# A change to a kernel

A Trainium2 kernel in raw Bass. Each change is traced through the code before it is run; then its result is given, and at the end why.

## The inputs

From the reference program:

~~~python
D_MODEL = 1024
BATCH = 1
SEQ = 256
DEPTH = 2
GRID_W = 64
CTX_LEN = 256
D_INNER = 2 * D_MODEL
SSD_WIDTH = D_INNER // 2
SSD_HEAD_DIM = 64
SSD_HEADS = SSD_WIDTH // SSD_HEAD_DIM
SSD_GROUPS = 2
SSD_STATE = 128
SSD_TAPS = 5
SSD_CHUNK = 128
CONF_WIDTH = D_INNER // 4
CONF_TAPS = 31
SC_WIDTH = D_INNER // 4
SC_TAPS = 3
D_FF = 2816
N_MOD = 9
MACARON_WEIGHT = 0.5
EPS = 1e-6
GN = SSD_GROUPS * SSD_STATE
XBC_WIDTH = SSD_WIDTH + 2 * GN
SSD_IN = XBC_WIDTH + 2 * SSD_HEADS
IN_WIDTH = SSD_IN + SSD_WIDTH + 2 * CONF_WIDTH + 3 * SC_WIDTH
kernel_name = "hybrid_ssd_conformer_shortconv_dit_block"
_drawn_inputs = setup_inputs
def setup_inputs(seed: int = 0) -> dict:
    key = jax.random.key(seed)
    ks = iter(jax.random.split(key, 32))
    nrm = lambda shape, s: jax.random.normal(next(ks), shape, jnp.float32) * s
    L = DEPTH
    dt0 = jnp.exp(jax.random.uniform(next(ks), (L, 2, SSD_HEADS), jnp.float32, np.log(1e-3), np.log(1e-1)))
    return {
        'x': nrm((BATCH, SEQ, D_MODEL), 1.0),
        'c': nrm((BATCH, D_MODEL), 1.0),
        'ctx': nrm((BATCH, CTX_LEN, D_MODEL), 1.0),
        'c_ctx': nrm((D_MODEL,), 1.0),
        'w_mod': nrm((L, D_MODEL, N_MOD * D_MODEL), D_MODEL ** -0.5),
        'b_mod': nrm((L, N_MOD * D_MODEL), 0.02),
        'norm_pre': 1.0 + nrm((L, 3, D_MODEL), 0.05),
        'norm_post': 1.0 + nrm((L, 3, D_MODEL), 0.05),
        'ffn_w_gate': nrm((L, 2, D_MODEL, D_FF), D_MODEL ** -0.5),
        'ffn_w_up': nrm((L, 2, D_MODEL, D_FF), D_MODEL ** -0.5),
        'ffn_w_down': nrm((L, 2, D_FF, D_MODEL), D_FF ** -0.5),
        'w_in': nrm((L, D_MODEL, IN_WIDTH), D_MODEL ** -0.5),
        'ssd_conv_w': nrm((L, SSD_TAPS, XBC_WIDTH), SSD_TAPS ** -0.5),
        'ssd_conv_b': nrm((L, XBC_WIDTH), 0.02),
        'ssd_dt_bias': dt0 + jnp.log(-jnp.expm1(-dt0)),
        'ssd_a_log': jnp.log(jax.random.uniform(next(ks), (L, 2, SSD_HEADS), jnp.float32, 1.0, 16.0)),
        'ssd_d': 1.0 + nrm((L, SSD_HEADS), 0.1),
        'ssd_norm': 1.0 + nrm((L, SSD_WIDTH), 0.05),
        'conf_conv_w': nrm((L, CONF_TAPS, CONF_WIDTH), CONF_TAPS ** -0.5),
        'conf_conv_b': nrm((L, CONF_WIDTH), 0.02),
        'conf_ln_g': 1.0 + nrm((L, CONF_WIDTH), 0.05),
        'conf_ln_b': nrm((L, CONF_WIDTH), 0.02),
        'sc_conv_w': nrm((L, SC_TAPS, SC_WIDTH), SC_TAPS ** -0.5),
        'sc_conv_b': nrm((L, SC_WIDTH), 0.02),
        'w_out': nrm((L, D_INNER, D_MODEL), D_INNER ** -0.5),
    }
def setup_inputs(seed=0):
    import zlib
    import numpy as np
    out = dict(_drawn_inputs(seed))
    spreads = {}
    factors = {'ssd_conv_b': 7.398,
     'ssd_d': 6.263,
     'ssd_norm': 3.129,
     'conf_conv_b': 8.0,
     'conf_ln_g': 5.852,
     'conf_ln_b': 35.163,
     'sc_conv_b': 7.854,
     'ctx': 4.19}
    for name, (base, spread) in spreads.items():
        noise = np.random.default_rng([zlib.crc32(name.encode()), seed]).standard_normal(out[name].shape)
        drawn = base * np.exp(spread * noise) if base else spread * noise
        out[name] = jnp.asarray(drawn.astype(out[name].dtype))
    for name, factor in factors.items():
        out[name] = (out[name] * factor).astype(out[name].dtype)
    return out
~~~

## The kernel

This version passes the check below. Parts that the changes do not touch are left out, as marked.

~~~python
from contextlib import ExitStack
import concourse.bass as bass
from concourse import mybir
F32 = mybir.dt.float32
F32R = mybir.dt.float32r
ALU = mybir.AluOpType
ACT = mybir.ActivationFunctionType
P = 128
CTX = 256
TOK = 512
TT = TOK // P
GRID = 64
EPS = 1e-6
FULL = (0, TOK)
LATENT = (CTX, TOK - CTX)
class Signal:
    def __init__(self, sem):
        self.sem, self.base, self.count = sem, 0, 0
    def inc(self, n=1):
        self.count += n
        return self.sem
    def at(self, k):
        return k + self.base if not isinstance(k, int) or k > 0 else self.base
    def landed(self, k):
        return 16 * k + self.base
    def own(self, but=0):
        return self.count - but
# ... lines 28 to 34 left out
def r32(ap):
    return ap.bitcast(F32)
def panel_src(w, k0, kn, c0):
    return w[k0 * P:(k0 + kn) * P, bass.ds(c0, 2 * P)].rearrange("(k p) n -> p k n", p=P)
# ... lines 39 to 43 left out
    ins = K.nc.scalar.activation(K.wh[:, half, 0:kn, :], K.raw[:, slot, 0:kn, half * P:half * P + P],
                                 ACT.Copy)
# ... lines 46 to 48 left out
    ins = K.nc.vector.tensor_tensor(K.wl[:, half, 0:kn, :], K.raw[:, slot, 0:kn, half * P:half * P + P],
                                    r32(K.wh[:, half, 0:kn, :]), ALU.subtract)
    ins.then_inc(K.lo_done.inc(), 1)
def weight_hi_parts(K, act, panel_k, slot, half, nth):
    act.wait_ge(K.raw_full[slot].sem, K.raw_full[slot].landed(panel_k))
    act.wait_ge(K.half_done.sem, K.half_done.at(nth - 1))
    for done, k in ((K.hi_first, slice(0, 4)), (K.hi_done, slice(4, 8))):
        ins = K.nc.scalar.activation(K.wh[:, half, k, :], K.raw[:, slot, k, half * P:half * P + P], ACT.Copy)
        ins.then_inc(done.inc(), 1)
def weight_lo_pool(K, pool, slot, half, kn, nth):
    for high, count, done, k in ((K.hi_first, nth - 1, K.lo_first, slice(0, 4)), (K.hi_done, nth + 1, K.lo_pool, slice(4, 8))):
        pool.wait_ge(high.sem, high.at(count))
        ins = K.nc.gpsimd.tensor_tensor(K.wl[:, half, k, :], K.raw[:, slot, k, half * P:half * P + P],
                                        r32(K.wh[:, half, k, :]), ALU.subtract)
        ins.then_inc(done.inc(), 1)
def split_ahead_act(K, act, halves=(0, 1)):
    act.wait_ge(K.raw_full[0].sem, K.raw_full[0].own())
    act.wait_ge(K.half_done.sem, K.half_done.own())
    for half in halves:
        ins = K.nc.scalar.activation(K.wh[:, half, :, :], K.raw[:, 0, :, half * P:half * P + P], ACT.Copy)
        ins.then_inc(K.hi_done.inc(), 1)
def split_ahead_dve(K, dve, halves=(0, 1)):
    for half in halves:
        dve.wait_ge(K.hi_done.sem, K.hi_done.own(1 - half))
        ins = K.nc.vector.tensor_tensor(K.wl[:, half, :, :], K.raw[:, 0, :, half * P:half * P + P],
                                        r32(K.wh[:, half, :, :]), ALU.subtract)
        ins.then_inc(K.lo_done.inc(), 1)
def product_half(K, pe, bank, half, kn, xh, xl, tok, first, last, nth, ready=None, after_k=None, low=None,
                 done="half"):
# ... lines 78 to 87 left out
        ins = K.nc.tensor.matmul(bank[:, 0:tn], K.wl[:, half, k, :], h, start=False, stop=last and k == kn - 1)
# ... lines 89 to 92 left out
def product_first_pair(K, pe, banks, uh, ul, tok):
# ... lines 94 to 97 left out
    for step in range(8 + behind):
        for half, k in ((0, step), (1, step - behind)):
# ... lines 100 to 103 left out
            K.nc.tensor.matmul(bank[:, 0:tn], K.wh[:, half, k, :], h, start=k == 0, stop=False)
            K.nc.tensor.matmul(bank[:, 0:tn], K.wh[:, half, k, :], l, start=False, stop=False)
# ... lines 106 to 114 stand in the diff
    if panel == first and group:
        pe.wait_ge(K.mod_row.sem, K.mod_row.at(group))
    n = panel - first
    row, region = 2 * (n % GROUP_ROWS), n // GROUP_ROWS
    for k in range(8):
        tile = COL * (k % 4)
        cond = K.cond[:, COL - 2 + COL * k - row:2 * COL - 2 + COL * k - row]
        out = K.bank[4][tile:tile + COL, region * 2 * P:(region + 1) * 2 * P]
        ins = K.nc.tensor.matmul(out, cond, raw[:, k, :], start=n == 0 and k < 4, stop=True, skip_group_check=True)
    ins.then_inc(K.mod_mm.inc(), 1)
def mod_rows_dve(K, dve, panel, panels, group):
    dve.wait_ge(K.mod_mm.sem, K.mod_mm.at(panel + 1))
# ... lines 127 to 139 stand in the diff
        turned = K.bank[bank][:, region * 2 * COL:(region + 1) * 2 * COL].rearrange("p (t j s) -> p t j s", t=2, s=2)[:, :, 0:n, :]
        f = q + 2 * region * GROUP_ROWS
        out = K.mod[:, layer, f:f + 2 * n, :].rearrange("p (j t) s -> p t j s", t=2)
        bias = K.par[:, layer, 0, f:f + 2 * n].rearrange("p (j t) -> p t j", t=2)
        for t in range(2):
            ins = K.nc.vector.tensor_tensor(out[:, t], turned[:, t], bias[:, t].unsqueeze(2).to_broadcast([P, n, 2]), ALU.add)
    ins.then_inc(K.mod_evac.inc(), 1)
# ... lines 147 to 149 left out
        ins = K.nc.tensor.matmul(K.bank[5 - s][:, t:t + 1], src[:, a + t * P:a + t * P + P], K.ones[:, 0:1],
                                 start=first and t == 0, stop=last, skip_group_check=True)
    ins.then_inc(K.stat_done[s].inc(), 1)
def pair_sums_dve(K, dve, squares, tok, i, nth):
    a, b = squares[:, 2 * i, 0:tok[1]], squares[:, 2 * i + 1, 0:tok[1]]
    dve.wait_ge(K.square_ready[0].sem, K.square_ready[0].at(8 * nth + 2 * i + 2))
    K.nc.vector.tensor_tensor(a, a, b, ALU.add).then_inc(K.pair_ready[0].inc(), 1)
# ... lines 157 to 163 left out
    ins = K.nc.scalar.activation(K.ms[:, 2 * s:2 * s + n], K.bank[5 - s][:, 0:n], ACT.Sqrt, scale=1.0 / width, bias=K.eps[:, 0:1])
# ... lines 165 to 171 left out
def rstd_pe(K, pe, tn, nth, s, bank_tokens=TOK):
    pe.wait_ge(K.rstd_ready[s].sem, K.rstd_ready[s].at(nth))
    for t in range(tn // P):
        bank, at = K.bank[6 + s + t * P // bank_tokens], t * P % bank_tokens
        ins = K.nc.tensor.matmul(bank[:, at:at + P], K.rstd[:, 2 * s + t:2 * s + t + 1].to_broadcast([P, P]), K.ident[:, :],
                                 start=True, stop=True)
# ... lines 178 to 180 left out
def prenorm_act(K, act, layer, which, tok, un_buf, uh):
    t0 = tok[0]
    for j in range(8):
        un = un_buf[:, j % 2, :]
        act.wait_ge(K.un_ready.sem, K.un_ready.at(j + 1))
        for s, a in streams(tok):
            ins = K.nc.scalar.activation(uh[:, j, t0 + a:t0 + a + CTX], un[:, a:a + CTX], ACT.Identity,
                                         bias=K.mod[:, layer, 24 * which + j, s:s + 1])
        ins.then_inc(K.uh_ready.inc(), 1)
def pre_gain_dve(K, dve, layer, which):
    nc = K.nc
    scale = K.mod[:, layer, 8 * (3 * which + 1):8 * (3 * which + 2), :]
    dve.wait_ge(K.mod_evac.sem, K.mod_evac.own())
    nc.vector.tensor_scalar(K.gain[:, :, :], scale, 1.0, None, ALU.add).then_inc(K.dve_step.inc(), 1)
    dve.wait_ge(K.dve_step.sem, K.dve_step.own())
    g = K.par[:, layer, 0, 72 + 8 * which:80 + 8 * which].unsqueeze(2).to_broadcast([P, 8, 2])
    nc.vector.tensor_tensor(K.gain[:, :, :], K.gain[:, :, :], g, ALU.mult).then_inc(K.dve_step.inc(), 1)
def prenorm_dve(K, dve, layer, which, tok, un_buf, uh, ul):
    t0 = tok[0]
    nc = K.nc
    def normed(j):
        dve.wait_ge(K.ul_ready.sem, K.ul_ready.own())
# ... lines 203 to 216 left out
def post_gain_dve(K, dve, layer, which, weight):
# ... lines 218 to 221 left out
    dve.wait_ge(K.dve_step.sem, K.dve_step.own())
    g = K.par[:, layer, 0, 96 + 8 * which:104 + 8 * which].unsqueeze(2).to_broadcast([P, 8, 2])
    nc.vector.tensor_tensor(K.pgain[:, :, :], K.pgain[:, :, :], g, ALU.mult).then_inc(K.pgain_ready.inc(), 1)
def post_tile_act(K, act, bank, j, tok, y, part=None, added=0):
# ... lines 226 to 232 left out
        ins = K.nc.scalar.activation(y[:, j, a:a + CTX], bank[:, a - a0:a - a0 + CTX], ACT.Copy, scale=K.pgain[:, j, s:s + 1])
    ins.then_inc(K.y_ready.inc(), 1)
def post_tile_dve(K, dve, at, ready, added):
# ... lines 236 to 239 left out
    total, more = K.sq[:, 0, a:a + n], K.sq[:, 1, a:a + n]
    K.nc.vector.tensor_tensor(total, total, more, ALU.add).then_inc(K.sq_added.inc(), 1)
POOL_TILES = (0, 1, 3, 4, 6)
OWN_TILES = (2, 5, 7)
SQUARE_ORDER = (0, 2, 1, 3, 5, 4, 6, 7)
def residual_tile_dve(K, dve, i, s, a, j, tok, y):
    t0 = tok[0] + a
    own = y[:, j, a:a + CTX]
    if j in POOL_TILES:
        K.nc.vector.tensor_tensor(own, own, K.bank[6 + s][:, 0:CTX], ALU.mult).then_inc(K.yr_ready.inc(), 1)
        return
    n = OWN_TILES.index(j)
    part = K.bank[2 - 2 * i + n // 2][:, n % 2 * CTX:n % 2 * CTX + CTX]
    K.nc.vector.tensor_tensor(part, own, K.bank[6 + s][:, 0:CTX], ALU.mult).then_inc(K.yb_ready.inc(), 1)
    dve.wait_ge(K.yb_ready.sem, K.yb_ready.at(3 * i + n + 1))
    ins = K.nc.vector.tensor_tensor(K.res[:, j, t0:t0 + CTX], K.res[:, j, t0:t0 + CTX], part, ALU.add)
# ... lines 256 to 269 left out
    ins = K.nc.scalar.activation(y[:, j, a:a + CTX], K.res[:, j, t0:t0 + CTX], ACT.Square)
    ins.then_inc(K.square_ready[s].inc(), 1)
def warm_pe(K, n, bank=4):
    for _ in range(n):
        K.nc.tensor.matmul(K.bank[bank][:, 0:2 * P], K.ident[:, :], K.tri[:, :, :].rearrange("p d n -> p (d n)"), start=True, stop=True)
class OutProduct:
    def __init__(self, K, w, parts, order, xh, xl, tok, xtok, y, halves, panels, before, next_norm, gain, mods=0,
                 mod_h=0, mod_layer=0, mod_q=0):
        self.K, self.w, self.parts, self.xh, self.xl, self.tok, self.xtok, self.y = K, w, parts, xh, xl, tok, xtok, y
        self.order = order
        self.halves, self.panels = halves, panels
        self.streams = streams(tok)
        self.sums = [before.get(s, (0, 0, 0))[0] for s in range(2)]
        self.norms = [before.get(s, (0, 0, 0))[1] for s in range(2)]
        self.squares = [before.get(s, (0, 0, 0))[2] for s in range(2)]
# ... lines 285 to 290 stand in the diff
        self.last = [p == max(q for q in range(len(order)) if order[q][0] == order[p][0]) for p in range(len(order))]
    def src(self, p):
        pair, part = self.order[p]
        return panel_src(self.w, self.kstart[part], self.parts[part], 2 * P * pair), self.parts[part]
# ... lines 295 to 302 stand in the diff
                src, kn = following[p + 2 - self.n_panels]
# ... lines 304 to 306 left out
            load_panel(K, sp, p % 2, src, kn)
    def pe(self, pe, bank_free, before, ready):
        K, n = self.K, 0
        ends = self.streams[-1]
        def part(half, i, nth, first, last, after_k=None):
# ... lines 312 to 314 left out
            k0, kn = self.kstart[part_no], self.parts[part_no]
# ... lines 316 to 318 left out
        for p, (pair, part_no) in enumerate(self.order):
            k0 = self.kstart[part_no]
            for half in range(2):
                j = 2 * pair + half
                if pair < 3:
# ... lines 324 to 328 left out
                    product_half(K, pe, K.bank[2 * (pair % 2) + half], half, self.parts[part_no], lambda k: self.xh(k0 + k),
                                 lambda k: self.xl(k0 + k), self.xtok, self.first[p], self.last[p], self.halves + n,
                                 ready.get(n))
# ... lines 332 to 346 stand in the diff
            part(half, 0, nth + half, False, True)
        if len(self.streams) == 2:
            def sums_after(k):
                if k == 4:
                    self.sums_pe(pe, 0)
# ... lines 352 to 356 left out
            if self.mods:
                pe.wait_ge(K.mod_evac.sem, K.mod_evac.own())
# ... lines 359 to 375 left out
        K, (s, a) = self.K, self.streams[i]
# ... lines 377 to 382 left out
        K, (s, a) = self.K, self.streams[i]
# ... lines 384 to 386 left out
    def act(self, act, skip=0):
        K = self.K
        for n in range(2 * self.n_panels + 2):
# ... lines 390 to 396 stand in the diff
                act.wait_ge(K.half_done.sem, K.half_done.at(self.halves + n - 1))
                post_tile_act(K, act, K.bank[2 * (j // 2 % 2) + j % 2], j, self.tok, self.y, None, j - 1 if j >= 2 else 0)
        def tile(i, half):
            last_stream = i == len(self.streams) - 1
            done, count = (K.half_done, self.halves + 2 * self.n_panels - 1 + half) if last_stream else (K.part_done, 1 + half)
            act.wait_ge(done.sem, done.at(count))
# ... lines 403 to 432 left out
    def dve(self, dve, skip=0):
        K = self.K
        for n in range(2 * self.n_panels + 2):
            p, half = n // 2, n % 2
            if skip <= n < 2 * self.n_panels:
                weight_lo(K, dve, p % 2, half, self.parts[self.order[p][1]], self.halves + n)
# ... lines 439 to 456 stand in the diff
            s = self.streams[i][0]
            rstd_dve(K, dve, CTX, self.norms[s] + norm, s)
        def residual(i, begin, end):
            s, a = self.streams[i]
            if begin == 0:
# ... lines 462 to 465 left out
        def pair(i, n):
            s, a = self.streams[i]
            dve.wait_ge(K.square_ready[s].sem, K.square_ready[s].at(self.squares[s] + 2 * n + 2))
            total, more = (self.y[:, j, a:a + CTX] for j in SQUARE_ORDER[2 * n:2 * n + 2])
            K.nc.vector.tensor_tensor(total, total, more, ALU.add).then_inc(K.pair_ready[s].inc(), 1)
# ... lines 471 to 502 left out
def feed_forward(K, layer, which, tok, mod_layer, mod_q, mods_loop, mods_down, following, next_norm):
# ... lines 504 to 506 left out
    w_mod = K.w_mod[mod_layer] if mod_layer is not None else None
    t0, tn = tok
    FT = K.d_ff // P
    pairs = FT // 2
# ... lines 511 to 517 stand in the diff
            hf = under.enter_context(nc.sbuf_tensor("hf" + tag, [P, FT, tn], F32))
        hl = mem.enter_context(nc.sbuf_tensor("hl" + tag, [P, FT, tn], F32R))
        with ExitStack() as up_mem:
# ... lines 521 to 527 stand in the diff
                         lambda dve: post_gain_dve(K, dve, layer, which, 0.5), mods_down, 4 * pairs if mods_loop else 0, mod_layer,
                         mod_q + (4 * pairs if mods_loop else 0))
        store = None if next_norm else Store(K, mem)
        block = mem.enter_context(nc.Block(no_gpsimd_drain=True))
        @block.sync
        def _(sp):
# ... lines 534 to 549 stand in the diff
            out.sp(sp, following)
            if store:
                store.sp(sp)
        @block.tensor
        def _(pe):
            def trip(i, first):
                for half in range(4):
                    if half % 2 == 0:
                        pe.wait_ge((K.silu_done, K.prod_done)[half // 2].sem, (K.silu_done, K.prod_done)[half // 2].at(2 * i))
# ... lines 559 to 570 stand in the diff
                if late and i == 4:
                    late.pe(pe)
            def bank_free(pair):
                read = (K.silu_done, K.prod_done)[pair]
                pe.wait_ge(read.sem, read.at(FT))
            def hidden_there(n):
                if n in (0, 4):
                    pe.wait_ge(K.hl_done.sem, K.hl_done.at(16 if n == 0 else FT))
            out.pe(pe, bank_free, hidden_there, {})
            if store:
# ... lines 581 to 586 stand in the diff
            prenorm_act(K, act, layer, which, tok, sil, uh)
            def hidden_hi(f):
                act.wait_ge(K.prod_done.sem, K.prod_done.at(f + 1))
                ins = nc.scalar.activation(hh[:, f, :], hf[:, f, :], ACT.Copy)
                ins.then_inc(K.hh_done.inc(), 1)
# ... lines 592 to 621 left out
        def _(dve):
            prenorm_dve(K, dve, layer, which, tok, sil, uh, ul)
            def product(i, j):
                dve.wait_ge(K.silu_done.sem, K.silu_done.at(2 * i + j + 1))
# ... lines 626 to 648 stand in the diff
                trip(i, False, False)
                if late and i == 5:
# ... lines 651 to 657 stand in the diff
class ScanPlan:
    def __init__(self, last):
        self.seqs = (0, 1)
        self.with_y = {0: not last, 1: True}
        self.states = {0: [(0, 0), (1, 0), (1, 1), (0, 1)], 1: [(0, 0), (1, 1)]}
        self.lo_on_dve = tuple(range(SCAN_AT + 1, SCAN_AT + 9))
# ... lines 664 to 668 left out
    def low_parts(self, K, n):
        if n < 2 or n in self.lo_on_dve:
            return self.low_there(K, n), None
        count = n + 1 - len([i for i in range(n + 1) if i < 2 or i in self.lo_on_dve])
        return (K.lo_first.sem, K.lo_first.at(count)), (K.lo_pool.sem, K.lo_pool.at(count))
    def unit(self, n):
# ... lines 675 to 678 left out
        steps, at = [], 0
# ... lines 680 to 686 left out
    def prev(seq, c, d):
        first = c == 0 if d == 0 else c == 1
# ... lines 689 to 705 left out
NH = len(HALVES)
# ... lines 707 to 726 left out
def mix_in(K, M, layer, last, following):
    nc = K.nc
    plan = ScanPlan(last)
    part = LATENT if last else FULL
    p0, pn = part
    steps_per_half = 2 if last else 4
    with ExitStack() as mem:
        def sb(name, shape, dt=F32):
            return mem.enter_context(nc.sbuf_tensor(f"{name}_{layer}", shape, dt))
# ... lines 736 to 741 left out
        with ExitStack() as early:
            def sb_early(name, shape, dt=F32):
                return early.enter_context(nc.sbuf_tensor(f"{name}_{layer}", shape, dt))
# ... lines 745 to 767 left out
        cum_rows = nc.dram_tensor(f"cum_rows_{layer}", [P, P], F32).ap()
# ... lines 769 to 771 left out
        par = K.par[:, layer]
# ... lines 773 to 1310 left out
HEADS, HD, GH = 16, 64, 8
MIX_ORDER = [(0, 1), (1, 1), (0, 0), (1, 0), (2, 0), (2, 1), (3, 0), (3, 1)]
def mix_out(K, M, layer, last, following):
# ... lines 1314 to 1316 left out
    with ExitStack() as mem:
        def sb(name, shape, dt=F32):
            return mem.enter_context(nc.sbuf_tensor(f"{name}_{layer}", shape, dt))
# ... lines 1320 to 1359 left out
        def _(dve):
            def normed(j):
                z = M.xbc[:, j, t0:t0 + tn]
                nc.vector.tensor_tensor(z, z, K.bank[6][:, 0:tn], ALU.mult).then_inc(K.yn_ready.inc(), 1)
# ... lines 1364 to 1386 left out
def mixer(K, layer, last, following):
    nc = K.nc
    M = Kern()
    with ExitStack() as mem:
        def sb(name, shape, dt=F32):
            return mem.enter_context(nc.sbuf_tensor(f"{name}_{layer}", shape, dt))
# ... lines 1393 to 1398 left out
PACKS = 3
def param_rows(K, layer):
    I = K.inputs
    rows = lambda ap: ap.rearrange("(a p) -> a p", p=P)
    return [
# ... lines 1404 to 1410 left out
        (2, 76, rows(I["conf_ln_g"][layer])),
        (2, 80, rows(I["conf_ln_b"][layer])),
        (2, 84, I["sc_conv_w"][layer].rearrange("k (a p) -> (k a) p", p=P)),
        (2, 96, rows(I["sc_conv_b"][layer])),
        (2, 100, rows(I["ssd_norm"][layer])),
# ... lines 1416 to 1424 stand in the diff
        for pack, row, src in param_rows(K, 1):
            sp.dma_start(self.pr[row:row + src.shape[0], pack, :], src).then_inc(K.params_late.inc(16), 16)
        for layer in range(K.layers):
            row = I["ssd_d"][layer].rearrange("(o h) -> o h", o=1).to_broadcast([P, 16])
            sp.dma_start(K.dload[:, layer, :], row).then_inc(K.small_in.inc(16), 16)
            for src, dst in ((I["ssd_dt_bias"], K.dtb), (I["ssd_a_log"], K.alog)):
                row = src[layer].rearrange("(o d) h -> o (d h)", o=1).to_broadcast([P, 32])
                sp.dma_start(dst[:, layer, :], row).then_inc(K.small_in.inc(16), 16)
    def pe(self, pe):
        K = self.K
        pe.wait_ge(K.params_late.sem, K.params_late.at(16 * len(param_rows(K, 1))))
        for n, rows in enumerate(PACK_ROWS):
            ins = K.nc.tensor.transpose(K.bank[5 + n][:, 0:rows], self.pr[0:rows, n, :], K.ident[0:rows, 0:rows])
        ins.then_inc(K.turn.inc(), 1)
    def act(self, act):
        K = self.K
        act.wait_ge(K.turn.sem, K.turn.at(1))
        for n, rows in enumerate(PACK_ROWS):
            ins = K.nc.scalar.activation(K.par[:, 1, n, 0:rows], K.bank[5 + n][:, 0:rows], ACT.Copy)
        ins.then_inc(K.turned.inc(), 1)
    def dve(self, dve):
        K = self.K
        dve.wait_ge(K.small_in.sem, K.small_in.at(16 * 3 * K.layers))
        for half in range(2):
            h = slice(64 * half, 64 * half + 64)
            d = K.dload[h, :, :].rearrange("p l (j two) -> p l two j", two=2)[:, :, half, :]
            K.nc.vector.tensor_copy(K.dskip[h, :, :], d).then_inc(K.small_seen.inc(), 1)
def opening(K, following):
    nc, I = K.nc, K.inputs
    L = K.layers
    with ExitStack() as mem:
        xt = mem.enter_context(nc.sbuf_tensor("xt", [P, TT, 8 * P], F32))
        pr = mem.enter_context(nc.sbuf_tensor("pr", [P, PACKS, P], F32))
        cr = mem.enter_context(nc.sbuf_tensor("cr", [16, P], F32))
        stage = mem.enter_context(nc.sbuf_tensor("stage", [P, 8, 8, 2 * P], F32))
        K.rows = mem.enter_context(nc.sbuf_tensor("mod_rows", [P, 4 * P], F32))
        block = mem.enter_context(nc.Block(no_gpsimd_drain=True))
# ... lines 1462 to 1464 left out
        def _(sp):
            sp.dma_start(cr[0:8, :], I["c_ctx"].rearrange("(a p) -> a p", p=P)).then_inc(K.cond_in.inc(16), 16)
            sp.dma_start(cr[8:16, :], I["c"][0].rearrange("(a p) -> a p", p=P)).then_inc(K.cond_in.inc(16), 16)
            for n in range(8):
                if n == 6:
                    load_panel(K, sp, 0, *following[0])
                src = panel_src(K.w_mod[0], 0, 8, 2 * P * n)
                sp.dma_start(stage[:, n, :, :], src).then_inc(K.stage_full[n].inc(16), 16)
            load_panel(K, sp, 1, *following[1])
        @block.gpsimd
        def _(pool):
            def select(out, pattern, base, mult, op, fill, after):
                pool.wait_ge(K.const_step.sem, after)
                return nc.gpsimd.affine_select(out=out, in_=out, compare_op=op, fill=fill, base=base,
                                               pattern=pattern, channel_multiplier=mult)
            nc.gpsimd.memset(K.ones[:, :], 1.0).then_inc(K.const_step.inc(), 1)
            nc.gpsimd.memset(K.ident[:, :], 0.0).then_inc(K.const_step.inc(), 1)
            nc.gpsimd.memset(K.tri[:, 0, :], 1.0).then_inc(K.const_step.inc(), 1)
            nc.gpsimd.memset(K.tri[:, 1, :], 1.0).then_inc(K.const_step.inc(), 1)
# ... lines 1484 to 1489 stand in the diff
            select(K.fold[:, :], [[-1, COL]], 0, 1, ALU.not_equal, 1.0, n).then_inc(K.fold_step.inc(), 1)
            for tile in range(1, 4):
                pool.wait_ge(K.fold_step.sem, K.fold_step.at(tile))
                nc.gpsimd.affine_select(out=K.fold[:, :], in_=K.fold[:, :], compare_op=ALU.not_equal, fill=1.0, base=-COL * tile,
                                        pattern=[[-1, COL]], channel_multiplier=1).then_inc(K.fold_step.inc(), 1)
            for d, (step, mult) in enumerate((([[1, P]], -1), (line, 1))):
                select(K.tri[:, d, :], step, 0, mult, ALU.is_ge, 0.0, n).then_inc(K.const_step.inc(), 1)
        @block.tensor
        def _(pe):
            def params():
# ... lines 1500 to 1502 left out
                for n in range(PACKS):
                    rows = PACK_ROWS[n]
                    ins = nc.tensor.transpose(K.bank[n][:, 0:rows], pr[0:rows, n, :], K.ident[0:rows, 0:rows])
                    ins.then_inc(K.turn.inc(), 1)
            def mods(first, end):
# ... lines 1508 to 1514 stand in the diff
            mods(0, 2)
# ... lines 1516 to 1537 left out
        def _(act):
            def params():
                for n in range(PACKS):
                    rows = PACK_ROWS[n]
                    act.wait_ge(K.turn.sem, K.turn.at(10 + n))
                    ins = nc.scalar.activation(K.par[:, 0, n, 0:rows], K.bank[n][:, 0:rows], ACT.Copy)
                    ins.then_inc(K.turned.inc(), 1)
            for t in range(TT):
                act.dma_start(xt[:, t, :], x_tiles[t]).then_inc(K.x_in.inc(16), 16)
# ... lines 1547 to 1553 stand in the diff
                act.wait_ge(K.turn.sem, K.turn.at(2 + j))
                nc.scalar.activation(K.res[:, j, :], K.bank[j % 4][:, :], ACT.Copy).then_inc(K.res_tail.inc(), 1)
# ... lines 1556 to 1565 left out
        def _(dve):
# ... lines 1567 to 1578 left out
            dve.wait_ge(K.turned.sem, K.turned.at(PACKS))
# ... lines 1580 to 1582 left out
class Store:
    BANKS = (0, 1, 5, 6)
    def __init__(self, K, mem):
        self.K = K
        self.ot = mem.enter_context(K.nc.sbuf_tensor("ot", [P, 2, 8 * P], F32))
    def pe(self, pe):
        K = self.K
# ... lines 1590 to 1596 left out
    def act(self, act):
        K = self.K
        for n in range(4):
# ... lines 1600 to 1602 left out
            ins.then_inc(K.turned.inc(), 1)
    def sp(self, sp):
        K = self.K
        for n in range(4):
            half = slice(n // 2 * 4 * P, (n // 2 + 1) * 4 * P)
# ... lines 1608 to 1614 stand in the diff
    K.layers = inputs["w_mod"].shape[0]
    K.d_ff = inputs["ffn_w_gate"].shape[3]
    K.w_mod, K.w_gate, K.w_up, K.w_down = (inputs[n] for n in ("w_mod", "ffn_w_gate", "ffn_w_up", "ffn_w_down"))
    K.w_in, K.w_out = inputs["w_in"], inputs["w_out"]
    assert inputs["w_mod"].shape[1] == 8 * P and K.d_ff % (2 * P) == 0 and 16 * P < K.d_ff <= 24 * P
    L = K.layers
    with ExitStack() as ctx:
        def sb(name, shape, dt=F32):
            return ctx.enter_context(nc.sbuf_tensor(name, shape, dt))
        K.signals = []
        def signal(name):
            K.signals.append(Signal(ctx.enter_context(nc.semaphore(name))))
            return K.signals[-1]
        K.a_exp = signal("a_exp")
        K.act_read = signal("act_read")
        K.act_step = signal("act_step")
        K.b_ready = signal("b_ready")
        K.b_turned = signal("b_turned")
        K.cb_mm = signal("cb_mm")
        K.cb_ready = signal("cb_ready")
        K.cent_ready = signal("cent_ready")
        K.cond_in = signal("cond_in")
        K.cond_ready = signal("cond_ready")
        K.const_step = signal("const_step")
        K.conv_done = signal("conv_done")
        K.cum_read = signal("cum_read")
        K.cum_ready = signal("cum_ready")
        K.decay_ready = signal("decay_ready")
        K.cumt_mm = signal("cumt_mm")
        K.cumt_out = signal("cumt_out")
        K.cumt_saved = signal("cumt_saved")
        K.decay_in = [signal(f"decay_in{n}") for n in range(DECAYS)]
        K.dt_abs = signal("dt_abs")
        K.dt_exp = signal("dt_exp")
        K.dt_ln = signal("dt_ln")
        K.dt_out = signal("dt_out")
        K.dt_mm = signal("dt_mm")
        K.dt_rows = signal("dt_rows")
        K.dt_raw = signal("dt_raw")
        K.dt_ready = signal("dt_ready")
        K.dt_u = signal("dt_u")
        K.dtw_hi = signal("dtw_hi")
        K.dtw_in = signal("dtw_in")
        K.dtw_ready = signal("dtw_ready")
        K.dve_read = signal("dve_read")
        K.dve_step = signal("dve_step")
        K.e_ready = signal("e_ready")
        K.g_ready = signal("g_ready")
        K.half_done = signal("half_done")
        K.hh_done = signal("hh_done")
        K.hi_done = signal("hi_done")
        K.hi_first = signal("hi_first")
        K.lo_first = signal("lo_first")
        K.hl_done = signal("hl_done")
        K.ln_ready = signal("ln_ready")
        K.lo_pool = signal("lo_pool")
        K.lo_done = signal("lo_done")
        K.m_ready = signal("m_ready")
        K.mean_ready = signal("mean_ready")
        K.mod_evac = signal("mod_evac")
        K.fold_step = signal("fold_step")
# ... lines 1676 to 1681 stand in the diff
        K.pads_zero = signal("pads_zero")
        K.part_done = signal("part_done")
        K.params_in = signal("params_in")
        K.params_late = signal("params_late")
        K.pgain_ready = signal("pgain_ready")
        K.prod_done = signal("prod_done")
        K.rb_ready = [signal(f"rb_ready{s}") for s in range(2)]
        K.res_ready = signal("res_ready")
        K.res_tail = signal("res_tail")
        K.yr_ready = signal("yr_ready")
        K.yb_ready = signal("yb_ready")
        K.square_ready = [signal(f"square_ready{s}") for s in range(2)]
# ... lines 1694 to 1719 left out
        K.xh_ready = signal("xh_ready")
# ... lines 1721 to 1733 stand in the diff
        K.tri = sb("tri", [P, 2, P])
# ... lines 1735 to 1737 left out
        sb("filler", [P, FILLER])
# ... lines 1739 to 1770 left out
~~~

## The check

Each version is built for the chip and then run in the instruction-level simulator with its race detector on. The run must end, and the outputs must be finite and agree with the reference within bounds. A version can fail by a data race, a semaphore race, a deadlock, NaN or inf, wrong values, a read of memory that it has not written, or a refusal by the build. The simulator fills memory that was never written with NaN and refuses most reads of bytes that still belong to an earlier tile. The race detector takes semaphore waits and drains, with what follows from them, as order. Queue order serves between TensorE's matmuls and transposes, except in the row-tile case below; on another engine it does not order a compute instruction's write after an earlier compute instruction's read, whatever the distance. It also counts as data races, when nothing orders them, two engines on one PSUM bank and 32-partition quadrant, reads included; two matmuls from different row tiles of one tiling mode into one bank and quadrant; and two Pool instructions in which different Q7 cores both read or both write the same 16 partitions, the cores being counted from each operand's start partition. A wait on an engine's compute instruction covers its earlier compute instructions. Most reads of SBUF or PSUM bytes last written under another tensor's name are refused, padding included.

## Change 1, to the kernel above

~~~diff
--- before.py
+++ after.py
@@ -106,9 +106,62 @@
             ins = K.nc.tensor.matmul(bank[:, 0:tn], K.wl[:, half, k, :], h, start=False, stop=k == 7)
             if k == 7:
                 ins.then_inc(K.half_done.inc(), 1)
-def load_mod(K, sp, w_mod, q, panel):
-    sp.wait_ge(K.mod_mm.sem, K.mod_mm.at(panel - 1))
-    sp.dma_start(K.raw_mod[:, panel % 2], panel_src(w_mod, 0, 8, P * q)).then_inc(K.mod_full[panel % 2].inc(16), 16)
+MOD_TILES = 4
+CHUNK_K = 2
+CHUNKS_PER_SET = 8 // CHUNK_K
+CHUNK_STEPS = 2 * CHUNK_K
+MOD_SLOTS = 3
+def load_mod(K, sp, w_mod, q, chunk):
+    k0, c0 = chunk % CHUNKS_PER_SET * CHUNK_K, P * (q + chunk // CHUNKS_PER_SET * MOD_TILES)
+    src = w_mod[k0 * P:(k0 + CHUNK_K) * P, bass.ds(c0, MOD_TILES * P)].rearrange("(k p) n -> p k n", p=P)
+    sp.wait_ge(K.mod_step.sem, K.mod_step.at(CHUNK_STEPS * (chunk - MOD_SLOTS + 1)))
+    sp.dma_start(K.raw_mod[:, chunk % MOD_SLOTS], src).then_inc(K.mod_full[chunk % MOD_SLOTS].inc(16), 16)
+def mod_weigh_dve(K, dve, chunk, first, sums):
+    n, part = (chunk - first) // CHUNKS_PER_SET, chunk % CHUNKS_PER_SET
+    full = K.mod_full[chunk % MOD_SLOTS]
+    dve.wait_ge(full.sem, full.landed(chunk // MOD_SLOTS + 1))
+    if part == 0:
+        dve.wait_ge(K.mod_mm.sem, K.mod_mm.at(sums + n // 2))
+    for kk in range(CHUNK_K):
+        k = part * CHUNK_K + kk
+        for s in range(2):
+            total, w = K.mod_acc[:, n % 2, s, :], K.raw_mod[:, chunk % MOD_SLOTS, kk, :]
+            c = K.cond[:, COL - 2 + COL * k + s:COL - 1 + COL * k + s]
+            if k == 0:
+                ins = K.nc.vector.tensor_scalar(total, w, c, None, ALU.mult)
+            else:
+                dve.wait_ge(K.mod_step.sem, K.mod_step.own(1))
+                ins = K.nc.vector.scalar_tensor_tensor(total, w, c, total, ALU.mult, ALU.add)
+            ins.then_inc(K.mod_step.inc(), 1)
+def mod_sum_pe(K, pe, n, count, first, group):
+    if group and n == 0:
+        pe.wait_ge(K.mod_row.sem, K.mod_row.at(group))
+    sets = min(2, count - n)
+    pe.wait_ge(K.mod_step.sem, K.mod_step.at(CHUNK_STEPS * (first + CHUNKS_PER_SET * (n + sets))))
+    for i in range(sets):
+        for s in range(2):
+            tile, row = COL * (2 * i + s), 2 * (n + i) + s
+            ins = K.nc.tensor.matmul(K.bank[4][tile:tile + COL, :], K.unit[:, COL - 1 - row:2 * COL - 1 - row], K.mod_acc[:, i, s, :],
+                                     start=n == 0, stop=True, skip_group_check=True)
+    ins.then_inc(K.mod_mm.inc(), 1)
+def mod_set_rows_dve(K, dve, sums, group):
+    dve.wait_ge(K.mod_mm.sem, K.mod_mm.at(sums))
+    dve.wait_ge(K.mod_fold.sem, K.mod_fold.at(group))
+    K.nc.vector.tensor_copy(K.rows[:, :], K.bank[4][:, :]).then_inc(K.mod_row.inc(), 1)
+def mod_set_turn_pe(K, pe, group):
+    pe.wait_ge(K.mod_row.sem, K.mod_row.at(group + 1))
+    pe.wait_ge(K.mod_evac.sem, K.mod_evac.at(group))
+    for t in range(MOD_TILES):
+        ins = K.nc.tensor.matmul(K.bank[7][:, t * COL:t * COL + COL], K.rows[:, t * P:t * P + P], K.fold[:, :], start=True, stop=True)
+    ins.then_inc(K.mod_fold.inc(), 1)
+def mod_set_out_dve(K, dve, layer, q, sets, group):
+    dve.wait_ge(K.mod_fold.sem, K.mod_fold.at(group + 1))
+    turned = K.bank[7][:, 0:MOD_TILES * COL].rearrange("p (t j s) -> p t j s", t=MOD_TILES, s=2)[:, :, 0:sets, :]
+    out = K.mod[:, layer, q:q + MOD_TILES * sets, :].rearrange("p (j t) s -> p t j s", t=MOD_TILES)
+    bias = K.par[:, layer, 0, q:q + MOD_TILES * sets].rearrange("p (j t) -> p t j", t=MOD_TILES)
+    for t in range(MOD_TILES):
+        ins = K.nc.vector.tensor_tensor(out[:, t], turned[:, t], bias[:, t].unsqueeze(2).to_broadcast([P, sets, 2]), ALU.add)
+    ins.then_inc(K.mod_evac.inc(), 1)
 COL = 32
 GROUP_ROWS = COL // 2
 def mod_mm(K, pe, raw, panel, group, first):
@@ -127,13 +180,13 @@
     dve.wait_ge(K.mod_fold.sem, K.mod_fold.at(group))
     cols = 2 * P * -(-panels // GROUP_ROWS)
     K.nc.vector.tensor_copy(K.rows[:, 0:cols], K.bank[4][:, 0:cols]).then_inc(K.mod_row.inc(), 1)
-def mod_turn_pe(K, pe, panels, group, bank=7):
+def mod_turn_pe(K, pe, panels, group, bank):
     pe.wait_ge(K.mod_row.sem, K.mod_row.at(group + 1))
     pe.wait_ge(K.mod_evac.sem, K.mod_evac.at(group))
     for t in range(2 * -(-panels // GROUP_ROWS)):
         ins = K.nc.tensor.matmul(K.bank[bank][:, t * COL:t * COL + COL], K.rows[:, t * P:t * P + P], K.fold[:, :], start=True, stop=True)
     ins.then_inc(K.mod_fold.inc(), 1)
-def mod_out_dve(K, dve, layer, q, panels, group, bank=7):
+def mod_out_dve(K, dve, layer, q, panels, group, bank):
     dve.wait_ge(K.mod_fold.sem, K.mod_fold.at(group + 1))
     for region in range(-(-panels // GROUP_ROWS)):
         n = min(panels - region * GROUP_ROWS, GROUP_ROWS)
@@ -285,6 +338,8 @@
         self.mods, self.mod_h, self.mod_layer, self.mod_q = mods, mod_h, mod_layer, mod_q
         self.next_norm, self.norm_follows, self.gain = next_norm, bool(next_norm), gain
         self.mod_group = 1 if mod_h else 0
+        self.mod_sets, self.loop_sets = mods // MOD_TILES, mod_h // MOD_TILES
+        self.loop_sums = (self.loop_sets + 1) // 2
         self.kstart = [sum(parts[:n]) for n in range(len(parts))]
         self.n_panels = len(order)
         self.first = [p == min(q for q in range(len(order)) if order[q][0] == order[p][0]) for p in range(len(order))]
@@ -295,8 +350,9 @@
     def sp(self, sp, following):
         K = self.K
         for p in range(self.n_panels):
-            if p < self.mods // 2:
-                load_mod(K, sp, K.w_mod[self.mod_layer], self.mod_q + 2 * p, self.mod_h // 2 + p)
+            for c in (2 * p + 1, 2 * p + 2):
+                if MOD_SLOTS - 1 - self.mod_h < c < self.mods:
+                    load_mod(K, sp, K.w_mod[self.mod_layer], self.mod_q - self.mod_h, self.mod_h + c)
             if p + 2 < self.n_panels:
                 src, kn = self.src(p + 2)
             elif p + 2 - self.n_panels < len(following):
@@ -332,15 +388,14 @@
                 elif not self.last[p]:
                     for i in range(len(self.streams)):
                         part(half, i, self.halves + n, self.first[p], False)
-                h = self.mod_h + n
-                if half and n < self.mods:
-                    full = K.mod_full[h // 2 % 2]
-                    pe.wait_ge(full.sem, full.landed(h // 4 + 1))
-                    mod_mm(K, pe, K.raw_mod[:, h // 2 % 2], h // 2, self.mod_group, self.mod_h // 2)
-                if n == 0 and self.mod_group:
-                    mod_turn_pe(K, pe, self.mod_h // 2, 0)
+                if n == 0 and self.loop_sets % 2:
+                    mod_sum_pe(K, pe, self.loop_sets - 1, self.loop_sets, 0, 0)
+                if n == 1 and self.mod_group:
+                    mod_set_turn_pe(K, pe, 0)
+                if n < self.mods and (n % 8 == 7 or n == self.mods - 1):
+                    mod_sum_pe(K, pe, n // 8 * 2, self.mod_sets, self.mod_h, self.mod_group)
                 if self.mods and n == self.mods + 1:
-                    mod_turn_pe(K, pe, self.mods // 2, self.mod_group)
+                    mod_set_turn_pe(K, pe, self.mod_group)
                 n += 1
         nth = self.halves + n - 2
         for half in range(2):
@@ -390,7 +445,7 @@
             p, half = n // 2, n % 2
             if skip <= n < 2 * self.n_panels:
                 weight_hi(K, act, self.panels + p // 2, p % 2, half, self.parts[self.order[p][1]], self.halves + n)
-            if n == 2:
+            if n == 6:
                 act.wait_ge(K.pgain_ready.sem, K.pgain_ready.at(1))
             if n >= 2 and self.last[p - 1] and self.order[p - 1][0] < 3:
                 j = 2 * self.order[p - 1][0] + half
@@ -439,18 +494,20 @@
             if n >= 2 and self.last[p - 1] and 0 < self.order[p - 1][0] * 2 + half < 6:
                 j = 2 * self.order[p - 1][0] + half
                 post_tile_dve(K, dve, (0, self.tok[1]), j + 1, j - 1)
-            if n == 0 and self.mod_group:
-                mod_rows_dve(K, dve, self.mod_h // 2 - 1, self.mod_h // 2, 0)
-            if n == 1:
+            if n == 1 and self.mod_group:
+                mod_set_rows_dve(K, dve, self.loop_sums, 0)
+            if n < self.mods:
+                mod_weigh_dve(K, dve, self.mod_h + n, self.mod_h, self.loop_sums)
+            if n == 2:
                 if self.mod_group:
-                    mod_out_dve(K, dve, self.mod_layer, self.mod_q - self.mod_h, self.mod_h // 2, 0)
+                    mod_set_out_dve(K, dve, self.mod_layer, self.mod_q - self.mod_h, self.loop_sets, 0)
                 self.gain(dve)
-            if n == 2 and self.next_norm:
+            if n == 3 and self.next_norm:
                 pre_gain_dve(K, dve, *self.next_norm)
             if self.mods and n == self.mods + 1:
-                mod_rows_dve(K, dve, (self.mod_h + self.mods) // 2 - 1, self.mods // 2, self.mod_group)
+                mod_set_rows_dve(K, dve, self.loop_sums + (self.mod_sets + 1) // 2, self.mod_group)
         if self.mods:
-            mod_out_dve(K, dve, self.mod_layer, self.mod_q, self.mods // 2, self.mod_group)
+            mod_set_out_dve(K, dve, self.mod_layer, self.mod_q, self.mod_sets, self.mod_group)
         def tile_squares(i, half):
             post_tile_dve(K, dve, (self.streams[i][1], CTX), 7 + 2 * i + half, 5 + (half and 1 + 2 * i))
         def factors(i, norm):
@@ -511,7 +568,8 @@
     with ExitStack() as mem:
         tag = f"{layer}{which}"
         if mods_loop or mods_down:
-            K.raw_mod = mem.enter_context(nc.sbuf_tensor("raw_mod" + tag, [P, 2, 8, 2 * P], F32))
+            K.raw_mod = mem.enter_context(nc.sbuf_tensor("raw_mod" + tag, [P, MOD_SLOTS, CHUNK_K, MOD_TILES * P], F32))
+            K.mod_acc = mem.enter_context(nc.sbuf_tensor("mod_acc" + tag, [P, 2, 2, MOD_TILES * P], F32))
             K.rows = mem.enter_context(nc.sbuf_tensor("mod_rows" + tag, [P, 4 * P], F32))
         hh = mem.enter_context(nc.sbuf_tensor("hh" + tag, [P, FT, tn], F32R))
         with ExitStack() as under:
@@ -521,7 +579,7 @@
             uh = up_mem.enter_context(nc.sbuf_tensor("uh" + tag, [P, 8, TOK], F32R))
             ul = up_mem.enter_context(nc.sbuf_tensor("ul" + tag, [P, 8, TOK], F32R))
             sil = up_mem.enter_context(nc.sbuf_tensor("sil" + tag, [P, 2, TOK], F32))
-            late = LateParams(K, up_mem) if (layer, which) == (0, 0) else None
+            late = LateParams(K) if (layer, which) == (0, 0) else None
         y = mem.enter_context(nc.sbuf_tensor("y" + tag, [P, 8, TOK], F32))
         out = OutProduct(K, w_down, (8, 8, FT - 16), [(pair, part) for pair in range(4) for part in ((0, 1, 2) if pair < 3 else (2, 0, 1))], lambda k: hh[:, k, :], lambda k: hl[:, k, :], tok, (0, tn), y,
                          4 * pairs, pairs, {}, next_norm,
@@ -534,16 +592,18 @@
             def next_panels(i, gate, up):
                 sp.wait_ge(K.lo_done.sem, K.lo_done.at(4 * i + 2))
                 load_panel(K, sp, 0, *gate)
-                if mods_loop:
-                    load_mod(K, sp, w_mod, mod_q + 4 * i + 2, 2 * i + 1)
+                mod_chunks(4 * i + 3, 4 * i + 4)
                 sp.wait_ge(K.lo_done.sem, K.lo_done.at(4 * i + 4))
                 load_panel(K, sp, 1, *up)
-            if mods_loop:
-                load_mod(K, sp, w_mod, mod_q, 0)
+                mod_chunks(4 * i + 4, 4 * i + 6)
+            def mod_chunks(begin, end):
+                for c in range(begin, min(end, CHUNKS_PER_SET * pairs + mods_down)):
+                    if mods_loop:
+                        load_mod(K, sp, w_mod, mod_q, c)
+            for c in range(MOD_SLOTS if mods_loop or mods_down else 0):
+                load_mod(K, sp, w_mod, mod_q, c)
             for i in range(pairs - 1):
                 next_panels(i, (panel_src(w_gate, 0, 8, 2 * P * i + 2 * P), 8), (panel_src(w_up, 0, 8, 2 * P * i + 2 * P), 8))
-                if mods_loop:
-                    load_mod(K, sp, w_mod, mod_q + 4 * i + 4, 2 * i + 2)
                 if late and i == 1:
                     late.sp(sp)
             next_panels(pairs - 1, out.src(0), out.src(1))
@@ -559,12 +619,12 @@
                     if first and half == 0:
                         product_first_pair(K, pe, K.bank, uh, ul, tok)
                     elif not (first and half == 1):
+                        def sums_after(k):
+                            if k == 1:
+                                mod_sum_pe(K, pe, i - 2, pairs, 0, 0)
                         product_half(K, pe, K.bank[half], half % 2, 8, lambda k: uh[:, k, :], lambda k: ul[:, k, :], tok,
-                                     True, True, 4 * i + half)
-                    if mods_loop and half % 2:
-                        panel = 2 * i + half // 2
-                        pe.wait_ge(K.mod_full[panel % 2].sem, K.mod_full[panel % 2].landed(panel // 2 + 1))
-                        mod_mm(K, pe, K.raw_mod[:, panel % 2], panel, 0, 0)
+                                     True, True, 4 * i + half, None,
+                                     sums_after if mods_loop and half == 0 and i >= 2 and i % 2 == 0 else None)
             trip(0, True)
             for i in range(1, pairs):
                 trip(i, False)
@@ -581,6 +641,10 @@
                 store.pe(pe)
         @block.gpsimd
         def _(pool):
+            for f in range(FT):
+                pool.wait_ge(K.hh_done.sem, K.hh_done.at(f + 1))
+                ins = nc.gpsimd.tensor_tensor(hl[:, f, :], hf[:, f, :], r32(hh[:, f, :]), ALU.subtract)
+                ins.then_inc(K.hl_done.inc(), 1)
             residual_pool(K, pool, tok, y)
         @block.scalar
         def _(act):
@@ -626,23 +690,23 @@
                 dve.wait_ge(K.half_done.sem, K.half_done.at(4 * i + 2 + j + 1))
                 ins = nc.vector.tensor_tensor(hf[:, 2 * i + j, :], sil[:, j, 0:tn], K.bank[2 + j][:, 0:tn], ALU.mult)
                 ins.then_inc(K.prod_done.inc(), 1)
-            def hidden_lo(f):
-                dve.wait_ge(K.hh_done.sem, K.hh_done.at(f + 1))
-                ins = nc.vector.tensor_tensor(hl[:, f, :], hf[:, f, :], r32(hh[:, f, :]), ALU.subtract)
-                ins.then_inc(K.hl_done.inc(), 1)
             def trip(i, first, last):
+                def weigh(part):
+                    if mods_loop:
+                        mod_weigh_dve(K, dve, CHUNKS_PER_SET * i + part, 0, 0)
                 if not first:
                     weight_lo(K, dve, 0, 1, 8, 4 * i + 1)
-                if not first:
-                    hidden_lo(2 * i - 1)
+                weigh(0)
                 weight_lo(K, dve, 1, 0, 8, 4 * i + 2)
+                weigh(1)
                 weight_lo(K, dve, 1, 1, 8, 4 * i + 3)
+                weigh(2)
                 if not last:
                     weight_lo(K, dve, 0, 0, 8, 4 * i + 4)
                 else:
                     weight_lo(K, dve, 0, 0, out.parts[0], 4 * pairs)
                 product(i, 0)
-                hidden_lo(2 * i)
+                weigh(3)
                 product(i, 1)
             trip(0, True, False)
             for i in range(1, pairs - 1):
@@ -651,7 +715,6 @@
                     late.dve(dve)
             trip(pairs - 1, False, True)
             weight_lo(K, dve, 0, 1, out.parts[0], 4 * pairs + 1)
-            hidden_lo(FT - 1)
             out.dve(dve, skip=2)
     K.end_phase(bool(following))
 CHUNKS = 2
@@ -1416,9 +1479,9 @@
     ]
 PACK_ROWS = (120, 124, 108)
 class LateParams:
-    def __init__(self, K, mem):
+    def __init__(self, K):
         self.K = K
-        self.pr = mem.enter_context(K.nc.sbuf_tensor("pr_late", [P, PACKS, P], F32))
+        self.pr = K.rows[:, 0:PACKS * P].rearrange("p (n r) -> p n r", n=PACKS)
     def sp(self, sp):
         K, I = self.K, self.K.inputs
         assert K.layers == 2
@@ -1484,6 +1547,9 @@
             nc.gpsimd.memset(K.cond[:, :], 0.0).then_inc(K.const_step.inc(), 1)
             nc.gpsimd.memset(K.fold[:, :], 0.0).then_inc(K.const_step.inc(), 1)
             nc.gpsimd.memset(K.eps[:, :], EPS).then_inc(K.const_step.inc(), 1)
+            nc.gpsimd.memset(K.unit[:, 0:COL - 1], 0.0).then_inc(K.const_step.inc(), 1)
+            nc.gpsimd.memset(K.unit[:, COL - 1:COL], 1.0).then_inc(K.const_step.inc(), 1)
+            nc.gpsimd.memset(K.unit[:, COL:], 0.0).then_inc(K.const_step.inc(), 1)
             n = K.const_step.count
             line = [[-1, P]]
             select(K.ident[:, :], line, 0, 1, ALU.not_equal, 1.0, n).then_inc(K.const_step.inc(), 1)
@@ -1508,7 +1574,7 @@
                 for panel in range(first, end):
                     pe.wait_ge(K.stage_full[panel].sem, K.stage_full[panel].landed(1))
                     mod_mm(K, pe, stage[:, panel], panel, 0, 0)
-            pe.wait_ge(K.const_step.sem, K.const_step.at(10))
+            pe.wait_ge(K.const_step.sem, K.const_step.at(13))
             pe.wait_ge(K.cond_in.sem, K.cond_in.at(32))
             nc.tensor.transpose(K.bank[0][:, 0:16], cr[:, :], K.ident[0:16, 0:16]).then_inc(K.turn.inc(), 1)
             pe.wait_ge(K.cond_ready.sem, K.cond_ready.at(1))
@@ -1547,7 +1613,7 @@
             for pack, row, src in param_rows(K, 0):
                 act.dma_start(pr[row:row + src.shape[0], pack, :], src).then_inc(K.params_in.inc(16), 16)
             act.wait_ge(K.turn.sem, K.turn.at(1))
-            act.wait_ge(K.const_step.sem, K.const_step.at(10))
+            act.wait_ge(K.const_step.sem, K.const_step.at(13))
             cond = K.cond[:, COL - 2:COL - 2 + 8 * COL].rearrange("p (k c) -> p k c", c=COL)[:, :, 0:2]
             nc.scalar.activation(cond, K.bank[0][:, 0:16].rearrange("p (s k) -> p k s", k=8), ACT.Silu).then_inc(K.cond_ready.inc(), 1)
             for j in range(1, 8, 2):
@@ -1608,7 +1674,7 @@
             sp.wait_ge(K.turned.sem, K.turned.at(n + 1))
             sp.dma_start(K.out[0, n % 2 * P:(n % 2 + 1) * P, half], self.ot[:, n % 2, half]).then_inc(K.stored.inc(16), 16)
         sp.wait_ge(K.stored.sem, K.stored.at(64))
-FILLER = 142
+FILLER = 142 - 64
 def hybrid_block(nc, inputs, out):
     K = Kern()
     K.nc, K.inputs, K.out = nc, inputs, out
@@ -1676,6 +1742,7 @@
         K.mod_fold = signal("mod_fold")
         K.mod_mm = signal("mod_mm")
         K.mod_row = signal("mod_row")
+        K.mod_step = signal("mod_step")
         K.ms_ready = [signal(f"ms_ready{s}") for s in range(2)]
         K.off_mm = signal("off_mm")
         K.off_used = signal("off_used")
@@ -1721,13 +1788,14 @@
         K.xl_ready = signal("xl_ready")
         K.yn_ready = signal("yn_ready")
         K.raw_full = [signal(f"raw_full{n}") for n in range(2)]
-        K.mod_full = [signal(f"mod_full{n}") for n in range(2)]
+        K.mod_full = [signal(f"mod_full{n}") for n in range(MOD_SLOTS)]
         K.stage_full = [signal(f"stage_full{n}") for n in range(8)]
         K.bank = [ctx.enter_context(nc.psum_tensor(f"bank{n}", [P, 512], F32)) for n in range(8)]
         K.par = sb("par", [P, L, PACKS, P])
         K.mod = sb("mod", [P, L, 72, 2])
         K.cond = sb("cond", [P, COL - 2 + 8 * COL])
         K.fold = sb("fold", [P, COL])
+        K.unit = sb("unit", [P, 2 * COL])
         K.gain, K.pgain = sb("gain", [P, 8, 2]), sb("pgain", [P, 8, 2])
         K.ms, K.rstd, K.eps = sb("ms", [P, TT]), sb("rstd", [P, TT]), sb("eps", [P, 16])
         K.ident, K.ones = sb("ident", [P, P]), sb("ones", [P, P])
~~~

### Trace

1. Diff in order.
- `load_mod`: chunks of two k-rows by 512 columns, three `raw_mod` slots, gated by `mod_step`.
- New `mod_weigh_dve`, `mod_sum_pe`, `mod_set_rows_dve`, `mod_set_turn_pe`, `mod_set_out_dve`: `mod_acc`, `unit`, banks 4 and 7.
- `mod_turn_pe`, `mod_out_dve`: default bank dropped.
- `OutProduct`: set counts; `sp`, `pe`, `act`, `dve` schedules by chunk.
- `feed_forward`: `raw_mod` 12 KiB per partition (was 16), `mod_acc` 8 KiB; SP chunk loads; PE sums inside `product_half`; `hidden_lo` moves to Pool.
- `LateParams.pr` becomes a view of `K.rows`.
- `unit` memsets, constant count 10 to 13, `FILLER` minus 64, semaphores `mod_step` and a third `mod_full`.

2. Constants. Three memsets are added before `n = K.const_step.count`, and both waits rise from 10 to 13, which matches. `unit` is 64 fp32 columns and `FILLER` loses 64, so those cancel. The three pieces cover columns 0–30, 31 and 32–63. The slice `COL - 1 - row:2 * COL - 1 - row` then has its 1 at index `row`. For sets 0–10 the highest row is 21, below 32. Initialisation is complete.

3. Weighing operands. `c` is column `COL - 2 + COL * k + s`, the place where the opening stores the silu of stream s for row k. `w`, `total` and `c` all start at partition 0 in SBUF, so the quadrant rule of the Trainium skill's VectorE page for two SBUF inputs is respected. Does an accumulate read its total too early? `mod_step.own(1)` covers every step but the latest one, which belongs to the other stream; the same stream's prior step is therefore complete. That question closes.

4. Pool now computes `hl[:, f]`. `hl` is allocated after `under` closes, so it apparently lies on `hf`. ACT reads `hf[:, f]` before it raises `hh_done`, and Pool waits `K.hh_done.at(f + 1)`. ACT itself waited `prod_done`, so the DVE write is ordered through that chain. One instruction reads and writes the same partitions at the same positions. PE waits `hl_done` at 16 and FT, which Pool increments in order of f. The removed DVE waits on `hh_done` guarded just this instruction's reads and write. No fault appears.

5. `LateParams.pr` in `K.rows`: 384 of 512 columns. The transposes are issued at trip 4 on PE. The DVE's later copy into `K.rows` waits `mod_mm`, incremented by a PE matmul issued after them; a wait on an engine's compute instruction covers its earlier compute instructions. The view is safe.

6. Now the chunk supply, taking a phase with `mods_loop` set and `pairs` = 2816/256 = 11. The DVE weighs `CHUNKS_PER_SET * i + part`, with part 0 to 3 in every trip: chunks 0–3, then 4–7, and on to 40–43. Every chunk number from 0 to 43 is needed.
SP loads 0, 1, 2 in the opening `for c in range(MOD_SLOTS ...)`. Then `next_panels(i)` runs `mod_chunks(4 * i + 3, 4 * i + 4)` and `mod_chunks(4 * i + 4, 4 * i + 6)`:
- i = 0: 3; 4, 5.
- i = 1: 7; 8, 9.
- i = 2: 11; 12, 13.
Python ranges exclude their end, so each trip supplies three chunks where DVE takes four. Chunks 6, 10, 14 and so on are absent.

7. Could some other line load chunk 6? The old third load, `load_mod(K, sp, w_mod, mod_q + 4 * i + 4, 2 * i + 2)`, is removed from the `for i` loop. `OutProduct.sp` loads `self.mod_h + c` with c at least 1, so from 45 when `mod_h` is 44, and only after the whole loop. That hunk of SP code is contiguous, with no omitted lines inside it. Nothing supplies chunk 6.
At the tail, i = 10 gives 43, 44, 45, and `OutProduct.sp` begins at c = 1, which is 45 again. The bookkeeping is therefore inconsistent there too.

8. What happens at chunk 6? It uses slot 0. `full.landed(chunk // MOD_SLOTS + 1)` is landed(3) = 48 relative to the base. Chunks 0 and 3 give `mod_full[0]` 32. The next load into slot 0 is chunk 9. Would chunk 9 raise it to 48 and let DVE continue on wrong data? Its load waits `CHUNK_STEPS * (9 - 3 + 1)` = 28 on `mod_step`, meaning chunks 0–6 weighed.

9. Stepping both queues in trip 1.
- DVE: `weight_lo` nth 5, weigh 4, `weight_lo` nth 6, weigh 5 (slot 2, landed(2) = 32 from chunks 2 and 5), `weight_lo` nth 7, then weigh 6. `mod_step` stands at 6 × 4 = 24. DVE waits `mod_full[0]` >= 48.
- SP with i = 1: `lo_done` 6 is met; panel 0; chunk 7 waits `mod_step` 20, met; `lo_done` 8 is met, because nth 7 precedes weigh 6; panel 1; chunk 8 waits 24, met; chunk 9 waits 28, unmet.
DVE waits for chunk 9's increment, and SP waits for DVE's steps 25 to 28. No other code increments either semaphore, so the cycle holds in every schedule.

10. Does another wait stop it earlier, or could the path be skipped? In trip 1 chunk 4 opens set 1 and waits `mod_mm` at 0 + 0, the base. PE's first `mod_sum_pe` comes at trip 2, so PE is not involved. The feed-forward calls are left out, but `mods_loop` has dedicated code throughout, and the rearranged loop is meant for a phase that sets it; the first block is the natural one, since the opening covers only 16 of the 72 tiles.

11. Remaining places, briefly. `mod_sum_pe` starts only the quadrants of its first call. With `mod_sets` = 1, two quadrants of bank 4 would stay stale; `mods_down` lies in omitted lines, so this stays undecided. The sums at n = 7 and the last n wait for the right step counts: for `mod_h` 44 and 12 chunks, n = 11 waits 4 × (44 + 12) = 224, correct. `mod_acc` reuse waits `mod_mm`. The buffers grow by about 4 KiB net, less the removed late-parameter tile; the total cannot be formed.

12. Ranking. The certain fault is the missing chunk, which ties SP and DVE together in the second trip of a loop with `mods_loop`. A space refusal and stale bank 4 quadrants are only possible, and nothing printed supports them. The forecast is a deadlock on `mod_full[0]` against `mod_step`.

Verdict before the run: it deadlocks (chance of passing: 3 in 100).

### Result

The version deadlocked.

~~~text
DeadlockException: Deadlock detected!
simulate(): machine quiescent with 53 timeline(s) still parked — deadlock:
  core 0 I-2499: parked on SemWait { wait: SyncWait { sync_type: semaphore, id: 139, ant_name: Some("hh_done"), wait_mode: sem_ge_imm, wait_value: Some(3), wait_reg: None }, receive_overhead_ns: 35 }
  core 0 I-2622: parked on SemWait { wait: SyncWait { sync_type: semaphore, id: 164, ant_name: Some("prod_done"), wait_mode: sem_ge_imm, wait_value: Some(3), wait_reg: None }, receive_overhead_ns: 8 }
  core 0 I-3108: parked on SemWait { wait: SyncWait { sync_type: semaphore, id: 207, ant_name: Some("mod_full0"), wait_mode: sem_ge_imm, wait_value: Some(48), wait_reg: None }, receive_overhead_ns: 11 }
[cut]
~~~

## Trying a fix

Steps 6 to 9 found this fault. I-3108, parked on mod_full0 at 48, is chunk 6's `landed(3)`. `prod_done` and `hh_done` at 3 are ACT and Pool awaiting tile 2's product behind it. SP's side is cut. Each trip needs a fourth chunk, without loading 45 twice.

~~~diff
--- before.py
+++ after.py
@@ -596,5 +596,5 @@
                 sp.wait_ge(K.lo_done.sem, K.lo_done.at(4 * i + 4))
                 load_panel(K, sp, 1, *up)
-                mod_chunks(4 * i + 4, 4 * i + 6)
+                mod_chunks(4 * i + 4, 4 * i + 5)
             def mod_chunks(begin, end):
                 for c in range(begin, min(end, CHUNKS_PER_SET * pairs + mods_down)):
@@ -605,4 +605,5 @@
             for i in range(pairs - 1):
                 next_panels(i, (panel_src(w_gate, 0, 8, 2 * P * i + 2 * P), 8), (panel_src(w_up, 0, 8, 2 * P * i + 2 * P), 8))
+                mod_chunks(4 * i + 5, 4 * i + 7)
                 if late and i == 1:
                     late.sp(sp)
~~~

Each non-final trip now loads chunks 4i+3 to 4i+6; the last call adds 43 and 44, and `OutProduct.sp` resumes at 45. Chunk 4i+6 waits only for chunk 4i+3, weighed at the end of trip i, and the next panel wait comes later still, so no cycle forms. No space is added. The remaining risk is a fault in the sums, the Pool split or the row folding, which the deadlock hid. A pass is likely. Chance of passing: 88 in 100.

The patched version passed the check.

The run confirms that the change ends and agrees with the reference once every chunk is supplied; the patched version was not run on a chip. The patch cures the fault and takes back no part of the change. Both hunks ran together, so neither is proven alone. "Each trip needs a fourth chunk" is false of the last: at i = 10 it needs 43 and 44. No other place needs mending.

## Why change 1 failed

A load stream must issue each chunk once, and before any load whose gate counts the weighing of that chunk. The rule comes from the code's own waits in `load_mod` and `mod_weigh_dve`. Before the change, SP issued panel 0 first, then panels `2 * i + 1` and `2 * i + 2` in each trip but the last, which issued `2 * i + 1` alone. That made every panel that PE consumed, `2 * i` and `2 * i + 1` in each trip. A chip would hang too: the Trainium skill's hang page lists unsatisfiable semaphore waits as a cause.

The trace in hindsight. The forecast of the trace was right, and by the true cause. Step 6 decided it by listing the loads trip by trip; steps 8 and 9 gave the exact wait that the run then showed.

Step 10 argued around the left-out `feed_forward` calls; the message confirms that a phase with `mods_loop` ran. Step 4's overlay of `hl` on `hf` was a guess. The space doubt of step 11 is settled: this version built, and the patched version keeps the same buffers. Its stale bank 4 quadrants remain undecided from the print; the patch leaves `mod_sum_pe` alone, and the patched version met the check.

To carry over. When a change re-cuts a stream of loads into smaller chunks over a ring of slots, list the chunk numbers that the loader issues for the opening, two trips and the hand-over, and compare them with those that the consumer waits for.
